# A change to a kernel

A Trainium2 kernel in Tile. Each change is traced through the code before it is run; then its result is given, and at the end why.

## The inputs

From the reference program:

~~~python
D_MODEL = 2048
BATCH = 1
SEQ = 512
DEPTH = 2
D_MIX = D_MODEL
SSD_WIDTH = D_MIX // 2
SSD_HEAD_DIM = 64
SSD_HEADS = SSD_WIDTH // SSD_HEAD_DIM
SSD_GROUPS = 2
SSD_STATE = 128
SSD_CONV = 4
SSD_CHUNK = 128
SSD_CONV_DIM = SSD_WIDTH + 2 * SSD_GROUPS * SSD_STATE
CFM_WIDTH = D_MIX // 4
CFM_KERNEL = 31
ATT_WIDTH = D_MIX // 4
ATT_HEAD_DIM = 64
ATT_V_DIM = 2 * ATT_HEAD_DIM
ATT_HEADS = ATT_WIDTH // ATT_V_DIM
Q_BLOCK = 128
ROPE_THETA = 10000.0
EPS = 1e-6
SPLIT_SIZES = (
    SSD_WIDTH,
    SSD_CONV_DIM,
    SSD_HEADS,
    CFM_WIDTH,
    CFM_WIDTH,
    CFM_WIDTH,
    ATT_HEADS * 2 * ATT_HEAD_DIM,
    ATT_HEADS * 2 * ATT_HEAD_DIM,
    ATT_HEADS * ATT_V_DIM,
    ATT_WIDTH,
)
D_IN = 6160
kernel_name = "hybrid_ssd_conformer_diffattn_parallel_heads"
_drawn_inputs = setup_inputs
def setup_inputs(seed: int = 0) -> dict:
    key = jax.random.key(seed)
    ks = jax.random.split(key, 24)
    f32 = jnp.float32
    nrm = lambda k, shape, s: jax.random.normal(k, shape, f32) * s
    u = jax.random.uniform(ks[6], (DEPTH, SSD_HEADS), f32)
    dt0 = jnp.exp(u * (math.log(0.1) - math.log(0.001)) + math.log(0.001))
    return {
        "x": nrm(ks[0], (BATCH, SEQ, D_MODEL), 1.0),
        "norm_w": 1.0 + nrm(ks[1], (DEPTH, D_MODEL), 0.02),
        "w_in": nrm(ks[2], (DEPTH, D_MODEL, D_IN), D_MODEL ** -0.5),
        "ssd_conv_w": nrm(ks[3], (DEPTH, SSD_CONV, SSD_CONV_DIM), SSD_CONV ** -0.5),
        "ssd_conv_b": nrm(ks[4], (DEPTH, SSD_CONV_DIM), 0.02),
        "ssd_dt_bias": dt0 + jnp.log(-jnp.expm1(-dt0)),
        "ssd_a_log": jnp.log(jax.random.uniform(ks[7], (DEPTH, SSD_HEADS), f32, 1.0, 16.0)),
        "ssd_d": 1.0 + nrm(ks[8], (DEPTH, SSD_HEADS), 0.1),
        "ssd_norm_w": 1.0 + nrm(ks[9], (DEPTH, SSD_WIDTH), 0.02),
        "cfm_conv_w": nrm(ks[10], (DEPTH, CFM_KERNEL, CFM_WIDTH), CFM_KERNEL ** -0.5),
        "cfm_conv_b": nrm(ks[11], (DEPTH, CFM_WIDTH), 0.02),
        "cfm_ln_w": 1.0 + nrm(ks[12], (DEPTH, CFM_WIDTH), 0.02),
        "cfm_ln_b": nrm(ks[13], (DEPTH, CFM_WIDTH), 0.02),
        "att_q_norm_w": 1.0 + nrm(ks[14], (DEPTH, ATT_HEAD_DIM), 0.02),
        "att_k_norm_w": 1.0 + nrm(ks[15], (DEPTH, ATT_HEAD_DIM), 0.02),
        "att_lambda_q1": nrm(ks[16], (DEPTH, ATT_HEAD_DIM), 0.1),
        "att_lambda_k1": nrm(ks[17], (DEPTH, ATT_HEAD_DIM), 0.1),
        "att_lambda_q2": nrm(ks[18], (DEPTH, ATT_HEAD_DIM), 0.1),
        "att_lambda_k2": nrm(ks[19], (DEPTH, ATT_HEAD_DIM), 0.1),
        "att_subln_w": 1.0 + nrm(ks[20], (DEPTH, ATT_V_DIM), 0.02),
        "w_out": nrm(ks[21], (DEPTH, D_MIX, D_MODEL), 0.5 * D_MIX ** -0.5),
    }
def setup_inputs(seed=0):
    import zlib
    import numpy as np
    out = dict(_drawn_inputs(seed))
    spreads = {}
    factors = {'norm_w': 3.501,
     'ssd_conv_b': 4.059,
     'ssd_norm_w': 5.877,
     'cfm_conv_b': 8.0,
     'cfm_ln_w': 8.0,
     'cfm_ln_b': 8.0,
     'att_q_norm_w': 8.0,
     'att_k_norm_w': 8.0,
     'att_lambda_q1': 2.979,
     'att_lambda_k1': 4.784,
     'att_lambda_q2': 6.321,
     'att_lambda_k2': 8.0,
     'att_subln_w': 8.0,
     'ssd_d': 42.695}
    for name, (base, spread) in spreads.items():
        noise = np.random.default_rng([zlib.crc32(name.encode()), seed]).standard_normal(out[name].shape)
        drawn = base * np.exp(spread * noise) if base else spread * noise
        out[name] = __import__('jax').numpy.asarray(drawn.astype(out[name].dtype))
    for name, factor in factors.items():
        out[name] = (out[name] * factor).astype(out[name].dtype)
    return out
~~~

## The kernel

This version passes the check below. Parts that the changes do not touch are left out, as marked.

~~~python
import math
from contextlib import ExitStack, nullcontext
import concourse.bass as bass
import concourse.tile as tile
from concourse import mybir
from concourse._compat import with_exitstack
F32 = mybir.dt.float32
F32R = mybir.dt.float32r
AF = mybir.ActivationFunctionType
ALU = mybir.AluOpType
AX = mybir.AxisListType
P = 128
S = 512
D = 2048
KB = D // P
DEPTH = 2
EPS = 1e-6
NEG = -1e30
LEAD = 2000
PL0, PL1, CL, QL, AL0, AL1, H0, HP, HL = 1, 2, 2, 2, 3, 1, 1, 5, 2
WARM = 2
TCUT, NPAD = (0, 7, 12, 18, 22, 26, 29, 32), 2
KORD = (0, 1, 2, 3, 6, 7, 4, 5)
CH_BC, CH_X0, CH_X1, CH_A, CH_G, CH_CZ, CH_Q, CH_K, CH_V, CH_AZ, CH_Z0, CH_Z1 = range(12)
CHUNK_COL = (2048, 1024, 1536, 2576, 3088, 3600, 4112, 4624, 5136, 5648, 0, 512)
PP_CW, PP_CB, PP_SN, PP_FW, PP_FB, PP_LW, PP_LB, PP_SL = 0, 48, 60, 68, 192, 196, 200, 204
PP_N = 205
RP_DTB, RP_AL, RP_QW, RP_KW, RP_LAM = 0, 16, 32, 96, 160
RP_N = 416
C_ID, C_TRI, C_STR, C_AM, C_ONE, C_DTS, C_ROPE = 0, 128, 256, 384, 512, 640, 656
C_N = 656 + 4 * 64
# ... lines 32 to 34 left out
):
    nc = tc.nc
    ctx_pool = lambda name, bufs, **kw: ctx.enter_context(tc.tile_pool(name=name, bufs=bufs, **kw))
    cpool = ctx_pool("const", 1)
    big = ctx_pool("big", 1)
    wraw = ctx_pool("wraw", 2)
    wsp = ctx_pool("wsp", 2)
    work = ctx_pool("work", 4)
    small = ctx_pool("small", 3)
    lay = ctx_pool("lay", 1)
# ... lines 45 to 47 left out
    V, A, G, T = nc.vector, nc.scalar, nc.gpsimd, nc.tensor
    urgent = lambda: tc.high_priority(2 * LEAD) if lead[0] else nullcontext()
    soon = lambda: tc.high_priority(LEAD)
    lead = [False]
    def rw():
        return work.tile([P, S + 4], F32, tag="rw", name="rw")[:, 0:S]
    def sa():
        return work.tile([P, S], F32, tag="sa", name="sa", bufs=3)
    def wt2():
        return work.tile([P, S], F32, tag="wT", name="wT", bufs=2)
    def psm():
        return ps_s.tile([P, S], F32, tag="ps_s", name="ps_s")
    def lt(shape, tag, dt=F32):
        return lay.tile(shape, dt, tag=tag, name=tag)
    blk = lambda n: slice(n * P, n * P + P)
    h8 = lambda ap: ap.rearrange("p (h d) -> p h d", h=8)
    v3 = lambda ap: ap.rearrange("p (a b) -> p a b", a=4)
    nwt = cpool.tile([P, DEPTH, KB], F32, name="nwt")
    cst = cpool.tile([P, C_N], F32, name="cst")
    ppt = cpool.tile([P, DEPTH, PP_N], F32, name="ppt")
    dsk = cpool.tile([P, DEPTH, 8], F32, name="dsk")
    epst = cpool.tile([P, 1], F32, name="epst")
# ... lines 70 to 74 left out
    xh = [cpool.tile([P, S], F32R, name=f"xh{k}") for k in range(KB)]
    xl = [cpool.tile([P, S], F32R, name=f"xl{k}") for k in range(KB)]
    def split(hi, lo, src):
        A.copy(hi, src)
        V.tensor_tensor(lo, src, hi.bitcast(F32), ALU.subtract)
    sqx = [None]
    def add_sq(k, src):
        if k == 0:
            sqx[0] = lt([P, S], "rb")
            A.activation(sqx[0], src, AF.Square)
        else:
            t = sa()
            A.activation(t, src, AF.Square)
            V.tensor_tensor(sqx[0], sqx[0], t, ALU.add)
    def split_scaled(hi, lo, src, scale):
        A.activation(hi, src, AF.Copy, scale=scale)
        V.scalar_tensor_tensor(lo, src, scale, hi.bitcast(F32), ALU.mult, ALU.subtract)
    def put_x(l, k, src):
        split_scaled(xh[k], xl[k], src, nwt[:, l, k:k + 1])
        add_sq(k, src)
    x1 = [dram.tile([P, S], F32, name=f"x1_{k}") for k in range(KB // 2)]
    x1t = [[dram.tile([P, S], F32, name=f"x1t_{t}_{e}") for e in range(2)] for t in range(4)]
    pace, pace_hi, evacuated = [None], [None], [None]
    def weights(src, raw=None, between=None, third=False):
        with urgent():
            if raw is None:
                raw = wraw.tile([P, 2, S], F32, tag="wraw", name="wraw")
                nc.sync.dma_start(out=raw, in_=src)
            h, lo = [big.tile([P, 2, S], F32R, tag=t3, name=n) if third else wsp.tile([P, 2, S], F32R, tag=n, name=n)
# ... lines 104 to 115 left out
    def after(n, fn):
        queue.append((clock[0] + n, fn))
    def paced(fn):
        with tc.issue_after(pace[0]):
            fn()
    def ahead(fn):
        def run():
            with soon():
                fn()
        return run
    def tick():
        clock[0] += 1
        due = [q for q in queue if q[0] <= clock[0]]
        queue[:] = [q for q in queue if q[0] > clock[0]]
        with soon():
            for _, fn in due:
                fn()
    def project(src, order, act, cm, jobs=(), pre=None):
        banks = [ps_p.tile([P, S], F32, tag="ps_p", name="ps_p") for _ in range(4)]
        N = KB // 2
        for n, kk in enumerate(order):
# ... lines 137 to 143 left out
            for j, b, m in order_jb:
# ... lines 145 to 147 left out
                ah, al = act[k]
                c = blk(b)
                w_, a_ = ((h, ah), (h, al), (lo, ah))[m] if cm else ((h, ah), (lo, ah), (h, al))[m]
                T.matmul(banks[b], w_[:, c] if cm else a_[:, c], a_ if cm else w_, start=first and m == 0, stop=last and m == 2)
# ... lines 152 to 154 left out
    def rsqrt_bcast(acc, n, tag):
        ps = psm()
        T.matmul(ps, ones, acc, start=True, stop=True)
        r = lt([P, S], tag)
        A.activation(r, ps, AF.Sqrt, scale=1.0 / n, bias=epst)
        V.reciprocal(r, r)
        return r
    with tc.high_priority(2 * LEAD):
        A.dma_start(out=nwt, in_=nw)
    z = sa()
    with tc.high_priority(2 * LEAD):
        V.memset(epst, EPS)
        A.activation(z[:, 0:1], epst, AF.Copy, scale=epst)
        V.memset(z, 0.0)
    idle = psm()
    for n in range(WARM):
        T.matmul(idle, z[:, 0:P], z, start=True, stop=True)
    def load_params():
        nc.sync.dma_start(out=cst, in_=consts)
        nc.sync.dma_start(out=ppt, in_=pp)
        for l in range(DEPTH):
            for half in range(2):
                nc.sync.dma_start(out=dsk[half * 64:half * 64 + 64, l, :], in_=dskip[l, half].partition_broadcast(64))
    first, xraw, xv = [], [], [None]
    def load_x(kk, w):
# ... lines 180 to 184 left out
        raw = None if kk else wraw.tile([P, 2, S], F32, tag="wraw", name="wraw")
        for j in range(2):
            k = 2 * kk + j
            if k < 12 and k % 2 == 0:
                xv[0] = big.tile([P, 2, S], F32, tag=f"xs{k // 2}" if k < 8 else ("vA", "vB")[(k - 8) // 2], name=f"xraw{k}")
            t = xv[0][:, k % 2, :] if k < 12 else big.tile([P, S], F32, tag=f"p{k - 12}", name=f"xraw{k}")
# ... lines 191 to 201 left out
    def dt_load(l):
        wd[0] = big.tile([P, KB, 32], F32, tag="p4", name="wd")
        V.memset(wd[0][:, :, 16:32], 0.0)
        G.dma_start(out=wd[0][:, :, 0:16], in_=w_dt[l])
        w = wd[0][:, :, 0:16]
        paced(lambda: V.tensor_tensor(w, w, nwt[:, l, :].unsqueeze(2).broadcast_to([P, KB, 16]), ALU.mult))
    def dt_mm(n, xs4, last=3):
        if n == 0:
            psd[0] = psm()
        for b in range(4):
            T.matmul(psd[0][32 * b:32 * b + 32, :], wd[0][:, 4 * n + b, :], xs4[b], start=(n == 0), stop=(n == last))
    x_mm = [lambda n=n: dt_mm(n, xraw[4 * n:4 * n + 4]) for n in range(4)]
    late = None
    for l in range(DEPTH):
        lam_init = 0.8 - 0.6 * math.exp(-0.3 * l)
        col = lambda c, l=l: ppt[:, l, c:c + 1]
        rpt = lt([P, RP_N], "rpt")
        row = lambda c, n, rpt=rpt: rpt[:, c:c + n]
        xact = [(xh[k], xl[k]) for k in range(KB)]
        def in_proj(ch, cm, jobs=(), pre=None, l=l, xact=xact, order=range(KB // 2)):
            return project([w_in[l, ch, kk] for kk in range(KB // 2)], order, xact, cm, jobs, pre)
        rstd_t = lt([P, 4], "rstd_t")
        rstd = lt([P, S], "rstd")
        def x_stats(rstd=rstd, rstd_t=rstd_t):
            ps = psm()
            T.matmul(ps, ones, sqx[0], start=True, stop=True)
            A.activation(rstd, ps, AF.Sqrt, scale=1.0 / D, bias=epst)
            V.reciprocal(rstd, rstd)
            for t in range(4):
                G.dma_start(out=rstd_t[:, t:t + 1], in_=rstd[0:1, blk(t)].rearrange("o (p q) -> o p q", q=1))
        def first_pre(kk, l=l, x_stats=x_stats):
            given = load_x(kk, w_in[l, CH_BC, kk]) if l == 0 else ()
            if l == 0 and kk == 7:
                x_stats()
            return given
        def par_load(l=l, rpt=rpt):
            nc.sync.dma_start(out=rpt, in_=rp[l].partition_broadcast(P))
        lmul = lt([P, 1], "lmul")
        def lam_job(row=row, lam_init=lam_init):
            lm = sa()[:, 0:128].rearrange("p (a d) -> p a d", a=2)
            lam = row(RP_LAM, 256).rearrange("p (a b d) -> p a b d", a=2, b=2)
            V.tensor_tensor(lm, lam[:, :, 0, :], lam[:, :, 1, :], ALU.mult)
            ls = small.tile([P, 2], F32, tag="ls", name="ls", bufs=1)
            V.tensor_reduce(ls, lm, AX.X, ALU.add)
            A.activation(ls, ls, AF.Exp)
            V.tensor_tensor(lmul, ls[:, 1:2], ls[:, 0:1], ALU.subtract)
            V.tensor_scalar(lmul, lmul, lam_init, None, ALU.subtract)
        if l == 0:
            jobs = [lambda: dt_load(0), x_mm[0], par_load, x_mm[1], lam_job, x_mm[2], lambda: None, x_mm[3]]
        else:
            jobs = late[:-1] + [lambda last=late[-1]: (last(), after(1, x_stats)), par_load, lam_job]
        banks = in_proj(CH_BC, True, jobs, first_pre, order=range(KB // 2) if l == 0 else KORD)
        lead[0] = True
        def evac(banks, pad=0, rstd=rstd):
            res = []
            with urgent():
                for b in banks:
                    t = work.tile([P, S + 4], F32, tag="rw", name="rw")
                    if pad:
                        V.memset(t[:, 0:pad], 0.0)
                    evacuated[0] = V.tensor_tensor(t[:, pad:pad + S], b, rstd, ALU.mult).ins
                    res.append(t)
            return res
        sm64 = lambda tag: lt([P, 4, 16], tag)
        dt, s1, s2, s3, a_t, acs, dec, cdec = (sm64(n) for n in ("dt", "s1", "s2", "s3", "a_t", "acs", "dec", "cdec"))
        acr = [None]
        dtr = [lt([P, S], "rc")]
        V.tensor_copy(dtr[0], psd[0])
        def dt_post(dtr=dtr, rstd_t=rstd_t, row=row, dt=dt, s1=s1, s2=s2, s3=s3, a_t=a_t):
            ps = psm()
            for t in range(4):
                T.matmul(ps[:, t * 16:t * 16 + 16], dtr[0][:, blk(t)], cst[:, C_DTS:C_DTS + 16], start=True, stop=True)
            V.tensor_tensor(dt, v3(ps[:, 0:64]), rstd_t.unsqueeze(2).broadcast_to([P, 4, 16]), ALU.mult)
            V.tensor_tensor(dt, dt, row(RP_DTB, 16).unsqueeze(1).broadcast_to([P, 4, 16]), ALU.add)
            V.scalar_tensor_tensor(s1, dt, -1.0, dt, ALU.mult, ALU.max)
            A.activation(s1, s1, AF.Exp, scale=-1.0)
            V.tensor_scalar(s2, s1, 2.0, None, ALU.add)
            V.reciprocal(s2, s2)
            V.tensor_tensor(s1, s1, s2, ALU.mult)
            V.tensor_tensor(s2, s1, s1, ALU.mult)
            V.tensor_scalar(s3, s2, 1.0 / 17.0, None, ALU.mult)
            for c in (15.0, 13.0, 11.0, 9.0, 7.0, 5.0, 3.0):
                V.scalar_tensor_tensor(s3, s3, 1.0 / c, s2, ALU.add, ALU.mult)
            V.tensor_scalar(s1, s1, 2.0, None, ALU.mult)
            V.scalar_tensor_tensor(s3, s3, 1.0, s1, ALU.add, ALU.mult)
            V.scalar_tensor_tensor(dt, dt, 0.0, s3, ALU.max, ALU.add)
            ea = lt([P, 16], "ea")
            with tc.issue_after(pace_hi[0]):
                A.activation(ea, row(RP_AL, 16), AF.Exp)
            V.scalar_tensor_tensor(a_t, dt, -1.0, ea.unsqueeze(1).broadcast_to([P, 4, 16]), ALU.mult, ALU.mult)
            after(3, dt_sums)
        def dt_sums(a_t=a_t, acs=acs, dec=dec, cdec=cdec, acr=acr):
            af = a_t.rearrange("p a b -> p (a b)")
            ps = psm()
            T.matmul(ps[:, 0:64], tri, af, start=True, stop=True)
            T.matmul(ps[:, 64:128], strict, af, start=True, stop=True)
            T.matmul(ps[:, 128:192], ones, af, start=True, stop=True)
            V.tensor_copy(acs, v3(ps[:, 0:64]))
            A.activation(dec, v3(ps[:, 64:128]), AF.Exp)
            A.activation(cdec, v3(ps[:, 128:192]), AF.Exp)
            ps = psm()
            for c in range(4):
                T.matmul(ps[0:16, blk(c)], a_t[:, c, :], tri, start=True, stop=True)
            r = lt([16, S], "rc")
            A.copy(r, ps[0:16, :])
            acr[0] = dram.tile([16, S], F32, name="acr")
            G.dma_start(out=acr[0], in_=r)
        def conv4(raw, ci, dst, col=col):
            w = lambda j: col(PP_CW + 4 * ci + j)
            with tc.issue_after(evacuated[0]):
                V.tensor_scalar(dst, raw[:, 3:3 + S], w(3), None, ALU.mult)
                for j in range(3):
                    V.scalar_tensor_tensor(dst, raw[:, j:j + S], w(j), dst, ALU.mult, ALU.add)
            A.activation(dst, dst, AF.Silu, bias=col(PP_CB + ci))
        raws = evac(banks, 3)
        bc2 = [big.tile([P, 2, S], F32, tag=t, name="bc") for t in ("vA", "vB")]
        bc = [bc2[i // 2][:, i % 2, :] for i in range(4)]
        bT, cT = bc[0:2], bc[2:4]
        jobs = [ahead(dt_post)] + [lambda i=i, raws=raws, bc=bc, conv4=conv4: conv4(raws[i], 8 + i, bc[i]) for i in range(4)]
        xs, xs2, bt_parts = [None] * 8, [None], []
        st, cbm, xdt, cb2 = [None] * 2, [None] * 2, [[None] * 4, [None] * 4], [None]
        def ssd_start(g, bT=bT, cT=cT, st=st, cbm=cbm, cb2=cb2, bt_parts=bt_parts):
            st[g] = big.tile([P, 4, S], F32, tag=("kT", "qT")[g], name=f"st{g}")
            ps = psm()
            for c in range(3):
                T.transpose(ps[:, blk(c)], bT[g][:, blk(c)], ident)
            bt_parts[:] = [lt([P, 3 * P], t, F32R) for t in ("rb", "rl")]
            split(*bt_parts, ps[:, 0:3 * P])
            ps = psm()
            for c in range(4):
                T.matmul(ps[:, blk(c)], bT[g][:, blk(c)], cT[g][:, blk(c)], start=True, stop=True)
            if g == 0:
                cb2[0] = big.tile([P, 2, S], F32, tag="tab", name="cb")
            cbm[g] = cb2[0][:, g, :]
            V.tensor_tensor(v3(cbm[g]), v3(ps), tri.unsqueeze(1).broadcast_to([P, 4, P]), ALU.mult)
        def ssd_chunk(g, c, xs=xs, st=st, xdt=xdt, dt=dt, dec=dec, cdec=cdec, bt_parts=bt_parts):
            bt8 = lambda t3: t3[:, c, 8 * g:8 * g + 8].unsqueeze(2).broadcast_to([P, 8, 64])
            ps = psm()
            for j in range(4):
                T.transpose(ps[:, blk(j)], xs[4 * g + j][:, blk(c)], ident)
            t = big.tile([P, S], F32, tag=f"p{c}", name=f"xdt{c}")
            V.tensor_tensor(h8(t), h8(ps), bt8(dt), ALU.mult)
            xdt[g][c] = t
            if c == 3:
                return
            dsx = sa()
            V.tensor_tensor(h8(dsx), h8(t), bt8(dec), ALU.mult)
            bh, bl = bt_parts
            dh, dl = [big.tile([P, S], F32R, tag=f"ca{2 * (c % 2) + n}", name="ds") for n in range(2)]
            split(dh, dl, dsx)
            def state():
                ps = psm()
                T.matmul(ps, bh[:, blk(c)], dh, start=True, stop=False)
                T.matmul(ps, bh[:, blk(c)], dl, start=False, stop=False)
                T.matmul(ps, bl[:, blk(c)], dh, start=False, stop=True)
                if c == 0:
                    A.copy(st[g][:, 0, :], ps)
                else:
                    V.tensor_tensor(h8(st[g][:, c, :]), h8(st[g][:, c - 1, :]), bt8(cdec), ALU.mult)
                    V.tensor_tensor(st[g][:, c, :], st[g][:, c, :], ps, ALU.add)
            after(CL, state)
        def ssd_pair(i, l=l, xs=xs, st=st, xdt=xdt, cbm=cbm, cT=cT, acs=acs, acr=acr):
            g, j = i // 4, i % 4
            m2 = big.tile([P, 2, S], F32, tag=("oA", "oB", "kh")[i % 3], name="m")
            ms = [m2[:, half, :] for half in range(2)]
            e = big.tile([P, S], F32, tag="p4", name="e") if i % 3 == 2 else wt2()
            for half in range(2):
                r = acr[0][2 * i + half]
                G.dma_start(out=ms[half], in_=r.partition_broadcast(P))
                G.dma_start(out=e[half * 64:half * 64 + 64, P:S], in_=r[P:S].partition_broadcast(64))
            def decays():
                for half in range(2):
                    m = ms[half]
                    with tc.issue_after(pace_hi[0]):
                        for c in range(4):
                            A.activation(m[:, blk(c)], m[:, blk(c)], AF.Relu, scale=-1.0,
                                         bias=acs[:, c, 2 * i + half:2 * i + half + 1])
                        A.activation(m, m, AF.Exp, scale=-1.0)
                    V.tensor_tensor(m, m, cbm[g], ALU.mult)
                A.activation(e[:, P:S], e[:, P:S], AF.Exp)
            def sums():
                yd = psm()
                for c in range(4):
                    for half in range(2):
                        hh = (2 * i + half) % 8 * 64
                        T.matmul(yd[half * 64:half * 64 + 64, blk(c)], xdt[g][c][:, hh:hh + 64], ms[half][:, blk(c)],
                                 start=True, stop=True)
                V.scalar_tensor_tensor(xs[i], xs[i], dsk[:, l, i:i + 1], yd, ALU.mult, ALU.add)
                yo = psm()
                for c in range(1, 4):
                    T.matmul(yo[:, blk(c)], st[g][:, c - 1, blk(j)], cT[g][:, blk(c)], start=True, stop=True)
                V.tensor_tensor(e[:, P:S], e[:, P:S], yo[:, P:S], ALU.mult)
                V.tensor_tensor(xs[i][:, P:S], xs[i][:, P:S], e[:, P:S], ALU.add)
            after(PL0, decays)
            after(PL0 + PL1, sums)
        def conv_x(i, raws, xs=xs, xs2=xs2, conv4=conv4):
            if i % 2 == 0:
                xs2[0] = big.tile([P, 2, S], F32, tag=f"xs{i // 2}", name=f"xs{i}")
            xs[i] = xs2[0][:, i % 2, :]
            conv4(raws[i % 4], i, xs[i])
        def ssd_jobs(g):
            jb = [lambda: ssd_start(g)] + [lambda c=c: ssd_chunk(g, c) for c in range(4)]
            for i in range(4 * g, 4 * g + 4):
                jb += [lambda i=i: ssd_pair(i)]
            return jb
        banks = in_proj(CH_X0, True, jobs)
        raws = evac(banks, 3)
        g0 = [lambda i=i, raws=raws: conv_x(i, raws) for i in range(4)] + ssd_jobs(0)
        banks = in_proj(CH_X1, True, g0[0:8])
        raws = evac(banks, 3)
        g1 = [lambda i=i, raws=raws: conv_x(i, raws) for i in range(4, 8)] + ssd_jobs(1)
        u, ca = [], []
        banks = in_proj(CH_A, True, g0[8:] + g1[0:4])
        with urgent():
            for i in range(4):
                t = big.tile([P, 30 + S], F32, tag=f"u{i}", name=f"u{i}")
                V.memset(t[:, 0:30], 0.0)
                V.tensor_tensor(t[:, 30:30 + S], banks[i], rstd, ALU.mult)
                u.append(t)
        banks = in_proj(CH_G, True, g1[4:])
        raws = evac(banks)
        def cfm_u(raws=raws, u=u):
            for i in range(4):
                t = raws[i][:, 0:S]
                A.activation(t, t, AF.Sigmoid)
                V.tensor_tensor(u[i][:, 30:30 + S], u[i][:, 30:30 + S], t, ALU.mult)
        def cfm_taps(i, lo, hi, u=u, ca=ca, col=col):
            w = lambda j: col(PP_FW + 31 * i + j)
            if lo == 0:
                ca.append(big.tile([P, S], F32, tag=f"ca{i}", name=f"ca{i}"))
                A.activation(ca[i], u[i][:, 30:30 + S], AF.Identity, scale=w(30), bias=col(PP_FB + i))
                lo = 1
            for j in range(lo - 1, hi - 1):
                V.scalar_tensor_tensor(ca[i], u[i][:, j:j + S], w(j), ca[i], ALU.mult, ALU.add)
        taps = [lambda i=i, lo=lo: paced(lambda: cfm_taps(i, lo, min(31, lo + 4))) for i in range(4) for lo in range(0, 31, 4)]
        def cfm_norm(ca=ca, col=col):
            mean = sa()
            V.tensor_tensor(mean, ca[0], ca[1], ALU.add)
            V.tensor_tensor(mean, mean, ca[2], ALU.add)
            V.tensor_tensor(mean, mean, ca[3], ALU.add)
            after(1, lambda: cfm_var(mean))
        def cfm_var(mean, ca=ca):
            ps = psm()
            T.matmul(ps, ones, mean, start=True, stop=True)
            mb = sa()
            A.activation(mb, ps, AF.Copy, scale=1.0 / 512)
            sqa = sa()
            for i in range(4):
                V.tensor_tensor(ca[i], ca[i], mb, ALU.subtract)
                if i == 0:
                    A.activation(sqa, ca[i], AF.Square)
                else:
                    t = sa()
                    A.activation(t, ca[i], AF.Square)
                    V.tensor_tensor(sqa, sqa, t, ALU.add)
            after(2, lambda: cfm_scale(sqa))
        def cfm_scale(sqa, ca=ca, col=col):
            rl = rsqrt_bcast(sqa, 512, "rl")
            for i in range(4):
                V.tensor_tensor(ca[i], ca[i], rl, ALU.mult)
                A.activation(ca[i], ca[i], AF.Silu, scale=col(PP_LW + i), bias=col(PP_LB + i))
        tabs = [None, None, None]
        def qk_tab(n, row=row, tabs=tabs):
            rpw = (RP_QW, RP_KW)[n]
            if n == 0:
                tabs[2] = big.tile([P, 2, 4, 4, 32], F32, tag="tab", name="tabs")
            tb = tabs[2][:, n]
            rope = cst[:, C_ROPE:C_ROPE + 256].rearrange("p (t c d) -> p t c d", t=4, c=2)
            for m_, (cs, wh) in enumerate(((0, 0), (1, 1), (0, 1), (1, 0))):
                V.scalar_tensor_tensor(tb[:, :, m_, :], rope[:, :, cs, :], (0.125, 1.0)[n],
                                       row(rpw + 32 * wh, 32).unsqueeze(1).broadcast_to([P, 4, 32]), ALU.mult, ALU.mult)
            tabs[n] = tb
        def evac_t(banks, rstd_t=rstd_t):
            res = []
            with urgent():
                for t in range(4):
                    x_ = rw()
                    A.activation(x_, banks[t], AF.Copy, scale=rstd_t[:, t:t + 1])
                    res.append(x_)
            return res
        qk = [None, None]
        def qk_norm(n, t, x_, tabs=tabs, qk=qk):
            if t == 0:
                qk[n] = big.tile([P, 4, S], F32, tag=("qT", "kT")[n], name=("qT", "kT")[n])
            sq = sa()
            A.activation(sq, x_, AF.Square)
            r = small.tile([P, 8], F32, tag="r8", name="r8")
            V.tensor_reduce(r, h8(sq), AX.X, ALU.add)
            A.activation(r, r, AF.Sqrt, scale=1.0 / 64, bias=epst)
            V.reciprocal(r, r)
            x3 = h8(x_)
            V.tensor_tensor(x3, x3, r.unsqueeze(2).broadcast_to([P, 8, 64]), ALU.mult)
            tab = lambda m_: tabs[n][:, t, m_:m_ + 1, :].broadcast_to([P, 8, 32])
            q_ = sa()
            q3, s3_ = h8(q_), h8(sq)
            lo_, hi_ = slice(0, 32), slice(32, 64)
            V.tensor_tensor(q3[:, :, lo_], x3[:, :, lo_], tab(0), ALU.mult)
            V.tensor_tensor(s3_[:, :, lo_], x3[:, :, hi_], tab(1), ALU.mult)
            V.tensor_tensor(q3[:, :, hi_], x3[:, :, hi_], tab(2), ALU.mult)
            V.tensor_tensor(s3_[:, :, hi_], x3[:, :, lo_], tab(3), ALU.mult)
            V.tensor_tensor(q3[:, :, lo_], q3[:, :, lo_], s3_[:, :, lo_], ALU.subtract)
            V.tensor_tensor(q3[:, :, hi_], q3[:, :, hi_], s3_[:, :, hi_], ALU.add)
            def turn():
                ps = psm()
                for h in range(4):
                    T.transpose(ps[:, blk(h)], q_[:, blk(h)], ident)
                A.copy(qk[n][:, :, blk(t)], v3(ps))
            after(QL, turn)
        tp = [taps[a:b] for a, b in zip(TCUT, TCUT[1:])]
        mix = lambda a, b: [x for n in range(max(len(a), len(b))) for x in
                            (a[len(a) * n // max(len(a), len(b)):len(a) * (n + 1) // max(len(a), len(b))]
                             + b[len(b) * n // max(len(a), len(b)):len(b) * (n + 1) // max(len(a), len(b))])]
        banks = in_proj(CH_Q, False, [cfm_u] + [lambda: qk_tab(0), lambda: qk_tab(1)] + tp[0])
        xq = evac_t(banks)
        banks = in_proj(CH_K, False, mix([ahead(lambda t=t, xq=xq: qk_norm(0, t, xq[t])) for t in range(4)], tp[1]))
        xk = evac_t(banks)
        v, o, o2 = [], [None] * 4, [None]
        parts = [None] * 4
        def head(h, qk=qk, parts=parts):
            for half in range(2):
                own, other = slice(half * 64, half * 64 + 64), slice(64 - half * 64, 128 - half * 64)
                q_, k_ = qk[0][own, h, :], qk[1][own, h, :]
                qs = lt([P, S], ("rb", "rl")[half], F32R)
                if half == 0:
                    kh2 = big.tile([P, 2, S], F32R, tag="kh", name="kh")
                    kl2 = big.tile([P, 2, S], F32R, tag="tab", name="kl")
                kh, kl = kh2[:, half, :], kl2[:, half, :]
                A.copy(kh[own, :], k_)
                A.copy(qs[own, :], q_)
                A.copy(kh[other, :], k_)
                V.tensor_tensor(qs[other, :], q_, qs[own, :].bitcast(F32), ALU.subtract)
                V.tensor_tensor(kl[own, :], k_, kh[own, :].bitcast(F32), ALU.subtract)
                V.tensor_tensor(kl[other, :], k_, kh[own, :].bitcast(F32), ALU.subtract)
                parts[half] = (qs, kh, kl)
        def att(qb, h, o=o, o2=o2, lmul=lmul, parts=parts):
            n, d0 = (qb + 1) * P, qb * P
            if h == 0:
                if qb % 2 == 0:
                    o2[0] = big.tile([P, 2, S], F32, tag=("oA", "oB")[qb // 2], name="o")
                o[qb] = o2[0][:, qb % 2, :]
            pt = []
            sm = small.tile([P, 2], F32, tag="sm", name="sm")
            for half in range(2):
                qs, kh, kl = parts[half]
                ps = psm()
                T.matmul(ps[:, 0:n], qs[:, d0:d0 + P], kh[:, 0:n], start=True, stop=False)
                T.matmul(ps[:, 0:n], qs[:, d0:d0 + P], kl[:, 0:n], start=False, stop=True)
                V.tensor_tensor(ps[:, d0:n], ps[:, d0:n], amask, ALU.add)
                mx = small.tile([P, 1], F32, tag="mx", name="mx")
                V.tensor_reduce(mx, ps[:, 0:n], AX.X, ALU.max, negate=True)
                p_ = big.tile([P, S], F32, tag=("p0", "p2", "p4")[(4 * h + qb) % 3] if half == 0 else ("p1", "p3")[qb % 2], name="p_")
                A.activation(p_[:, 0:n], ps[:, 0:n], AF.Exp, bias=mx, accum_out=sm[:, half:half + 1])
                pt.append(p_)
            rs = small.tile([P, 2], F32, tag="rs", name="rs", bufs=6)
            V.reciprocal(rs, sm)
            rt = small.tile([P, 1], F32, tag="rt", name="rt")
            V.scalar_tensor_tensor(rt, sm[:, 0:1], rs[:, 1:2], lmul, ALU.mult, ALU.mult)
            V.scalar_tensor_tensor(pt[0][:, 0:n], pt[1][:, 0:n], rt, pt[0][:, 0:n], ALU.mult, ALU.add)
            after(AL0, lambda: att_turn(qb, h, pt[0], rs))
        osum = lt([P, 4, 4], "osum")
        def att_turn(qb, h, w, rs):
            n = (qb + 1) * P
            ps = psm()
            for kb in range(qb + 1):
                T.transpose(ps[:, blk(kb)], w[:, blk(kb)], ident)
            wT = wt2()
            A.copy(wT[:, 0:n], ps[:, 0:n])
            after(AL1, lambda: att_o(qb, h, wT, rs))
        def att_o(qb, h, wT, rs, v=v, o=o, osum=osum):
            ps = psm()
            for kb in range(qb + 1):
                T.matmul(ps[:, 0:P], wT[:, blk(kb)], v[kb][:, blk(h)], start=(kb == 0), stop=(kb == qb))
            A.activation(o[qb][:, blk(h)], ps[:, 0:P], AF.Copy, scale=rs[:, 0:1])
            if h == 3:
                sq = sa()
                A.activation(sq, o[qb], AF.Square)
                V.tensor_reduce(osum[:, qb, :], v3(sq), AX.X, ALU.add)
                r = osum[:, qb, :]
                A.activation(r, r, AF.Sqrt, scale=1.0 / P, bias=epst)
                V.reciprocal(r, r)
                V.tensor_tensor(v3(o[qb]), v3(o[qb]), r.unsqueeze(2).broadcast_to([P, 4, P]), ALU.mult)
        def att_start():
            for h in range(4):
                after(HP * h + H0, lambda h=h: head(h))
                for qb in range(4):
                    after(HP * h + H0 + HL + qb, lambda h=h, qb=qb: att(qb, h))
        banks = in_proj(CH_V, False, mix([ahead(lambda t=t, xk=xk: qk_norm(1, t, xk[t])) for t in range(4)], tp[2]) + [att_start])
        with urgent():
            for t in range(4):
                if t % 2 == 0:
                    v2 = big.tile([P, 2, S], F32, tag=("vA", "vB")[t // 2], name="v")
# ... lines 593 to 596 left out
        def silus(raws):
            for t in raws:
                A.activation(t[:, 0:S], t[:, 0:S], AF.Silu)
        def gate(i, t, xs=xs, sqy=sqy):
            t = t[:, 0:S]
            V.tensor_tensor(xs[i], xs[i], t, ALU.mult)
            if i == 0:
                sqy[0] = lt([P, S], "rc")
                A.activation(sqy[0], xs[i], AF.Square)
            else:
                A.activation(t, xs[i], AF.Square)
                V.tensor_tensor(sqy[0], sqy[0], t, ALU.add)
        ry, yv = [None], [None]
        yact = [None] * 16
        def ssd_out(i, xs=xs, ry=ry, yact=yact, col=col, yv=yv):
            ts = [wt2(), wt2()]
            for n in range(2):
                V.scalar_tensor_tensor(ts[n], xs[i + n], col(PP_SN + i + n), ry[0], ALU.mult, ALU.mult)
            if i < 4:
                yv[0] = big.tile([P, 2, S], F32R, tag=("vA", "vB")[i // 2], name=f"ysh{i}")
            ysl = big.tile([P, 2, S], F32R, tag=f"xs{i // 2}", name=f"ysl{i}")
            for n in range(2):
                hi = yv[0][:, n, :] if i < 4 else big.tile([P, S], F32R, tag=f"p{i + n - 4}", name=f"ysh{i + n}")
                split(hi, ysl[:, n, :], ts[n])
                yact[i + n] = (hi, ysl[:, n, :])
        def ssd_rms(ry=ry, sqy=sqy):
            ry[0] = rsqrt_bcast(sqy[0], 1024, "rb")
# ... lines 624 to 627 left out
        raws = evac(banks)
        banks = in_proj(CH_AZ, False, [lambda raws=raws: silus(raws)]
                        + [lambda i=i, raws=raws: gate(4 + i, raws[i]) for i in range(4)] + tp[5] + [ssd_rms])
        yah = big.tile([P, 4, S], F32R, tag="qT", name="yah")
        yal = big.tile([P, 4, S], F32R, tag="kT", name="yal")
        zs = []
        with urgent():
            for t in range(4):
                z = rw()
                A.activation(z, banks[t], AF.Silu, scale=rstd_t[:, t:t + 1])
                zs.append(z)
        sls = lt([P, 1], "sls")
        V.tensor_scalar(sls, col(PP_SL), 1.0 - lam_init, None, ALU.mult)
        def att_out(t, zs=zs, o=o, yah=yah, yal=yal, sls=sls):
            V.tensor_tensor(zs[t], zs[t], o[t], ALU.mult)
            def turn():
                ps = psm()
                for h in range(4):
                    T.transpose(ps[:, blk(h)], zs[t][:, blk(h)], ident)
                split_scaled(yah[:, :, blk(t)], yal[:, :, blk(t)], v3(ps), sls)
            after(1, turn)
        for h in range(4):
# ... lines 650 to 653 left out
        def cfm_out(i, raws=raws, ca=ca, yact=yact):
            t = raws[i][:, 0:S]
            V.tensor_tensor(t, t, ca[i], ALU.mult)
            hi = big.tile([P, S], F32R, tag=f"u{i}", name=f"ych{i}")
            lo = big.tile([P, S], F32R, tag=f"ca{i}", name=f"ycl{i}")
            split(hi, lo, t)
            yact[8 + i] = (hi, lo)
        cjobs = [lambda raws=raws: silus(raws)] + [lambda i=i: cfm_out(i) for i in range(4)]
        k1 = lambda j: 12 + j if j < 4 else 4 + j
        def s_make(j, yact=yact, k1=k1):
            f = lambda ap: ap.bitcast(F32)
            a, b, t0, t1 = sa(), sa(), slice(0, 256), slice(256, 512)
            V.tensor_tensor(a, f(yact[j][0]), f(yact[j][1]), ALU.add)
            V.tensor_tensor(b, f(yact[k1(j)][0]), f(yact[k1(j)][1]), ALU.add)
            q = wt2()
            V.tensor_tensor(q[:, t0], b[:, t1], a[:, t1], ALU.subtract)
            V.scalar_tensor_tensor(q[:, t1], q[:, t0], -1.0, a[:, t0], ALU.mult, ALU.subtract)
            split(xh[8 + j], xl[8 + j], q)
            r = wt2()
            V.tensor_tensor(r[:, t0], a[:, t0], a[:, t1], ALU.subtract)
            V.scalar_tensor_tensor(r[:, t1], q[:, t1], -1.0, b[:, t0], ALU.mult, ALU.subtract)
            split(xh[j], xl[j], r)
        jobs = cjobs + ([lambda l=l: dt_load(l + 1)] if l < DEPTH - 1 else [])
        for dc in range(2):
            ts = []
            def res(k, ts=ts, l=l):
                t = rw()
                G.dma_start(out=t, in_=xT[k] if l == 0 else x1[k])
                ts.append(t)
# ... lines 683 to 687 left out
            for b in range(4):
                k = 4 * dc + b
                with urgent():
                    V.tensor_tensor(ts[b], ts[b], banks[b], ALU.add)
                if l == DEPTH - 1:
                    nc.sync.dma_start(out=out[k], in_=ts[b])
# ... lines 694 to 698 left out
        def load(src):
            n = raws_n[0]
            raws_n[0] += 1
            if n < 4 or n % 4 < 2:
                raw = wraw.tile([P, 2, S], F32, tag="wraw", name="wraw")
            else:
                raw = big.tile([P, 2, S], F32, tag=("vA", "vB")[n % 2], name="wraw")
            nc.sync.dma_start(out=raw, in_=src)
            return raw
        def w_first(s_):
            chain[s_] = big.tile([P, 2, S], F32, tag=("oA", "oB", "kh", "tab")[s_], name="wsum")
            nc.sync.dma_start(out=chain[s_], in_=quarter(0, 0, s_))
            return chain[s_]
        def w_add(q, e):
            def run(s_):
                raw = load(quarter(q, e, s_))
                with tc.issue_after(before[-2]):
                    V.tensor_tensor(chain[s_], chain[s_], raw, ALU.add)
                return chain[s_]
            return run
        def w_less(s_):
            raw = load(quarter(0, 0, s_))
            with tc.issue_after(before[-2]):
                V.tensor_tensor(raw, chain[s_], raw, ALU.subtract)
            return raw
        before, steps = [], [0]
        def product(src, lhs, banks, start, jobs=(), halves=False):
            for s_ in range(4):
                with urgent():
# ... lines 728 to 738 left out
                for j, t, c in jt:
                    hi, lo = lhs(2 * s_ + j, t)
                    h, wl = wt[j]
                    again = dict(skip_group_check=True) if not start else {}
                    out_ = banks[t][:, c]
                    T.matmul(out_, hi, h[:, c], start=start and s_ == 0 and j == 0, stop=False, **again)
                    T.matmul(out_, hi, wl[:, c], start=False, stop=False, **again)
                    T.matmul(out_, lo, h[:, c], start=False, stop=s_ == 3 and j == 1, **again)
                for job in jobs[len(jobs) * s_ // 4:len(jobs) * (s_ + 1) // 4]:
                    job()
        part = lambda hl, n: (hl[0][:, blk(n)], hl[1][:, blk(n)])
        slab = lambda k: (xh[k], xl[k])
        pa, pb = [[ps_p.tile([P, S], F32, tag="ps_p", name="ps_p") for _ in range(2)] for _ in range(2)]
        pc = [psm() for _ in range(2)]
        e_in = (lambda t, e: xr[t, e]) if l == 0 else (lambda t, e: x1t[t][e])
        def x_rows(tiles, t0, e):
            for n in range(2):
                G.dma_start(out=tiles[n], in_=e_in(t0 + n, e))
            return tiles
        def each(op, dst, b):
            for n in range(2):
                V.tensor_tensor(dst[n], dst[n], b[n], op)
        xk = [None] * KB
        nxt = l < DEPTH - 1
        def turn(t, e, c, xk=xk):
            ps = psm()
            for b in range(4):
                T.transpose(ps[:, blk(b)], c[:, blk(b)], ident)
            for b in range(4):
                k = 8 + 4 * e + b
                if xk[k] is None:
                    xk[k] = rw() if e else big.tile([P, S], F32, tag=f"p{b}", name=f"x1_{k}")
                with tc.issue_after(pace_hi[0]):
                    A.copy(xk[k][:, blk(t)], ps[:, blk(b)])
        def done(tiles, t0, e, l=l):
            for n in range(2):
                nc.sync.dma_start(out=out[8 + 2 * (t0 + n) + e], in_=tiles[n]) if l == DEPTH - 1 else \
                    G.dma_start(out=x1t[t0 + n][e], in_=tiles[n])
        def again(k, xk=xk):
            xp = big.tile([P, 2, S], F32, tag=f"xs{(2, 3, 0, 1)[k // 2]}", name=f"x1_{k}")
            for n in range(2):
                xk[k + n] = xp[:, n, :]
                G.dma_start(out=xp[:, n, :], in_=x1[k + n])
        def put(*ks, l=l, xk=xk):
            for k in ks:
                put_x(l + 1, k, xk[k])
        ptile = lambda n: big.tile([P, S], F32, tag=f"p{n}", name="rows")
# ... lines 786 to 789 left out
        def rows_in(key, tiles, t0, e):
            rows[key] = x_rows(tiles(), t0, e)
        def p1_copy():
            rows["p"] = [wt2(), wt2()]
            with tc.issue_after(pace_hi[0]):
                for n in range(2):
                    A.copy(rows["p"][n], pa[n])
        op = lambda o, key, b: later(lambda: each(o, rows[key], rows[b] if isinstance(b, str) else b))
        SUB, ADD = ALU.subtract, ALU.add
        turns = lambda key, t0, e: [only(lambda n=n: turn(t0 + n, e, rows[key][n])) for n in range(2)]
        seq = lambda *fns: lambda: [fn() for fn in fns]
        rows_in("21", lambda: [lt([P, S], "rl"), lt([P, S], "rc")], 2, 0)
        product(w_first, lambda j, t: part(yact[j], t), pa, True, jobs)
        product(w_add(0, 1), lambda j, t: part(slab(8 + j), t), pc, True, [
            lambda: rows_in("22", lambda: [ptile(0), ptile(1)], 2, 1), p1_copy, none, op(SUB, "22", "p")])
        product(w_add(1, 1), lambda j, t: part(slab(8 + j), 2 + t), pb, True, [
            op(SUB, "22", pc), none, lambda: rows_in("12", lambda: [ptile(2), ptile(3)], 0, 1), none])
        product(lambda s_: load(quarter(1, 1, s_)), lambda j, t: part(slab(j), 2 + t), pc, False, [
            op(SUB, "12", pb), op(SUB, "12", "p"), op(ADD, "21", "p"), none])
        product(w_less, lambda j, t: part(slab(j), t), pb, False, [
            seq(op(SUB, "12", pc), lambda: done(rows["12"], 0, 1)),
            lambda: rows_in("11", lambda: [wt2(), wt2()], 0, 0), *turns("12", 0, 1)])
        product(lambda s_: load(quarter(1, 0, s_)), lambda j, t: part(yact[k1(j)], t), pa, False, [
            seq(op(SUB, "22", pb), lambda: done(rows["22"], 2, 1), only(lambda: (again(0), again(2)))),
            none, seq(*turns("22", 2, 1)), only(later(lambda: put(0, 1)))])
        product(w_add(1, 0), lambda j, t: part(yact[k1(j)], 2 + t), pb, False, [
            seq(op(ADD, "11", pa), lambda: done(rows["11"], 0, 0)), only(later(lambda: put(2, 3))),
            *turns("11", 0, 0)], halves=not nxt)
# ... lines 818 to 850 left out
def kernel(**inputs):
# ... lines 852 to 855 left out
    L = DEPTH
# ... lines 857 to 880 left out
    }
    nc = bacc.Bacc("TRN2", target_bir_lowering=False, num_devices=1)
    args = [nc.dram_tensor(n, v.shape, mybir.dt.from_np(v.dtype), kind="ExternalInput").ap() for n, v in arrays.items()]
    out = nc.dram_tensor("out", (KB, P, S), F32, kind="ExternalOutput").ap()
# ... lines 885 to 894 left out
~~~

## The check

Each version is built for the chip and then run in the instruction-level simulator with its race detector on. The run must end, and the outputs must be finite and agree with the reference within bounds. A version can fail by a data race, a semaphore race, a deadlock, NaN or inf, wrong values, a read of memory that it has not written, or a refusal by the build. The simulator fills memory that was never written with NaN and refuses most reads of bytes that still belong to an earlier tile. Tile gives a tile its slot at its first write; tiles of one tag take their slots in the order in which the code first writes them, while other ready work may be reordered; a deadlock over slots is found when the kernel is built. The race detector takes semaphore waits and drains, with what follows from them, as order. Queue order serves between TensorE's matmuls and transposes, except in the row-tile case below; on another engine it does not order a compute instruction's write after an earlier compute instruction's read, whatever the distance. It also counts as data races, when nothing orders them, two engines on one PSUM bank and 32-partition quadrant, reads included; two matmuls from different row tiles of one tiling mode into one bank and quadrant; and two Pool instructions in which different Q7 cores both read or both write the same 16 partitions, the cores being counted from each operand's start partition. A wait on an engine's compute instruction covers its earlier compute instructions. Most reads of SBUF or PSUM bytes last written under another tensor's name are refused, padding included.

## Change 1, to the kernel above

~~~diff
--- before.py
+++ after.py
@@ -364,34 +364,33 @@
             g, j = i // 4, i % 4
             m2 = big.tile([P, 2, S], F32, tag=("oA", "oB", "kh")[i % 3], name="m")
             ms = [m2[:, half, :] for half in range(2)]
-            e = big.tile([P, S], F32, tag="p4", name="e") if i % 3 == 2 else wt2()
+            e2 = [big.tile([P, S], F32, tag="p4", name="e") if i % 3 == 2 else wt2(),
+                  big.tile([P, 30 + S], F32, tag=f"u{i % 3}", name="e")]
             for half in range(2):
-                r = acr[0][2 * i + half]
-                G.dma_start(out=ms[half], in_=r.partition_broadcast(P))
-                G.dma_start(out=e[half * 64:half * 64 + 64, P:S], in_=r[P:S].partition_broadcast(64))
+                G.dma_start(out=ms[half], in_=acr[0][2 * i + half].partition_broadcast(P))
             def decays():
                 for half in range(2):
-                    m = ms[half]
+                    m, e = ms[half], e2[half]
                     with tc.issue_after(pace_hi[0]):
+                        A.activation(e[:, P:S], m[:, P:S], AF.Exp)
                         for c in range(4):
                             A.activation(m[:, blk(c)], m[:, blk(c)], AF.Relu, scale=-1.0,
                                          bias=acs[:, c, 2 * i + half:2 * i + half + 1])
                         A.activation(m, m, AF.Exp, scale=-1.0)
                     V.tensor_tensor(m, m, cbm[g], ALU.mult)
-                A.activation(e[:, P:S], e[:, P:S], AF.Exp)
+                    V.tensor_tensor(e[:, P:S], e[:, P:S], cT[g][:, P:S], ALU.mult)
             def sums():
                 yd = psm()
                 for c in range(4):
                     for half in range(2):
                         hh = (2 * i + half) % 8 * 64
-                        T.matmul(yd[half * 64:half * 64 + 64, blk(c)], xdt[g][c][:, hh:hh + 64], ms[half][:, blk(c)],
-                                 start=True, stop=True)
+                        out_ = yd[half * 64:half * 64 + 64, blk(c)]
+                        T.matmul(out_, xdt[g][c][:, hh:hh + 64], ms[half][:, blk(c)], start=True, stop=c == 0)
+                    for half in range(2) if c else ():
+                        hh = (2 * i + half) % 8 * 64
+                        out_ = yd[half * 64:half * 64 + 64, blk(c)]
+                        T.matmul(out_, st[g][:, c - 1, hh:hh + 64], e2[half][:, blk(c)], start=False, stop=True)
                 V.scalar_tensor_tensor(xs[i], xs[i], dsk[:, l, i:i + 1], yd, ALU.mult, ALU.add)
-                yo = psm()
-                for c in range(1, 4):
-                    T.matmul(yo[:, blk(c)], st[g][:, c - 1, blk(j)], cT[g][:, blk(c)], start=True, stop=True)
-                V.tensor_tensor(e[:, P:S], e[:, P:S], yo[:, P:S], ALU.mult)
-                V.tensor_tensor(xs[i][:, P:S], xs[i][:, P:S], e[:, P:S], ALU.add)
             after(PL0, decays)
             after(PL0 + PL1, sums)
         def conv_x(i, raws, xs=xs, xs2=xs2, conv4=conv4):
~~~

### Trace

**Step 1. The diff, hunk by hunk.**
- `e` becomes `e2`, two tiles per pair. `e2[0]` keeps the old tag choice (`p4` or `wT`). `e2[1]` is `[P, 30 + S]` from `big` (one slot per tag), tag `u0`, `u1` or `u2` by `i % 3`.
- The 64-partition DMAs into `e` are gone. Only `ms[half]` is loaded.
- `decays`: `e[:, P:S] = Exp(m[:, P:S])` before the Relu overwrites `m`, then `e *= cT[g]` on VectorE.
- `sums`: the `yo` bank goes. For c = 1..3, `st` × `e2[half]` is accumulated into `yd` on top of the `xdt` × `ms` product.

**Step 2. Arithmetic of the new product.** The old code formed `st^T cT`, then multiplied by exp(acs) per head and column. `e2[half]` now holds exp(acs[t])·C[n,t] over state rows n. `st[g][:, c - 1, hh:hh + 64]` has shape [128, 64], and `e2[half][:, blk(c)]` has shape [128, 128], so the output is [64, 128]. For i = 5, half 1: hh = 11 % 8 · 64 = 192. The old `blk(j)` with j = 1 was 128..255, whose upper half starts at 192. The same columns are used.

**Step 3. Do the accumulation flags survive?** For c = 1 the order is half 0 start, half 1 start, half 0 add, half 1 add. Half 0 writes quadrants 0-1 and half 1 writes quadrants 2-3. The Trainium skill's PSUM page says a `first_mm` clears bits only in the bank and quadrants it writes, so half 1's start leaves half 0's bits set. Each add meets set bits on exactly its own columns. The next c starts after both groups are closed, and finished data is not cleared. Both matmuls use all 128 rows, so there is a single row tile. Nothing wrong here.

**Step 4. Is `m` read by the Exp before it is overwritten?** The Exp into `e` is traced before the Relu loop. Tile tracks the write after read on `m`. The DMA wrote all 512 columns of `m`. Columns 0..127 of `e` are neither written nor read, since `e2` is used only for c ≥ 1. The first-read question closes with `for half in range(2) if c else ()`.

**Step 5. Who else holds tags `u0..u2`?** The tag is shared with the padded CFM tiles: `t = big.tile([P, 30 + S], F32, tag=f"u{i}", name=f"u{i}")`, written just after `in_proj(CH_A, ...)`. The shape fits. What matters is the order.
- `g0` has 4 convs, 1 start, 4 chunks and 4 pairs, 13 jobs. `g0[8:]` is chunk 3 and pairs 0..3, run inside CH_A, before the CFM tiles are written. Pair 0 takes `u0`, pair 1 `u1`, pair 2 `u2`, pair 3 `u0`. They end at `sums`, and the CFM tiles can follow.
- `g1[4:]` is start, 4 chunks and pairs 4..7, run inside CH_G, after the CFM tiles are written. Pair 4 takes `u1`, pair 5 `u2`, pair 6 `u0`, pair 7 `u1`.

**Step 6. Pair 4 in detail.** Slot `u1` is owned by `u[1]`, first written by `V.memset(t[:, 0:30], 0.0)`. `u[1]` is still to be read and written by `cfm_u`, then read by `cfm_taps(1, ...)`. The release depends on every accessor of the tile. So pair 4's first write of `e2[1]`, the half 1 Exp, must wait for the last tap on `u[1]`. Could that just be a delay? That depends on what the taps need.

**Step 7. When can the last tap on `u[1]` run?** `taps` has 8 entries per i, so `u[1]` owns entries 8..15. `TCUT` gives tp[1] = 7..11 and tp[2] = 12..17. Entries 12..15 are traced inside `in_proj(CH_V, ...)`, each under `paced`, that is `tc.issue_after(pace[0])`. The lines that set `pace` are left out. Since `paced` holds VectorE taps, and the edge acts only on the engine of `pace[0]`, it points to a VectorE instruction for them to be held at all. A recent one of the running projection, such as a weight split, is the reading that the name and the uses support. If so, entry 15, near the middle of CH_V, follows a split that needs weight slots freed by earlier CH_V matmuls.

**Step 8. What do CH_V's matmuls need?**
- Four `ps_p` banks. PSUM has eight in all and `psm` needs its share, so CH_K's banks must be evacuated.
- `evac_t` of CH_K writes `rw` tiles, and the tag has four slots, held by `xq`.
- `xq` is freed by `qk_norm(0, ...)`, which reads `tabs`.
- `tabs` uses tag `tab`, whose slot belongs to `cb`. `cb` is read by `V.tensor_tensor(m, m, cbm[g], ALU.mult)` in pairs 4..7.
- For pair 4, half 1, that multiply follows the Relu on `m`, which must follow the Exp that reads `m` into `e2[1]`.
- That Exp waits for `u[1]`.

The cycle closes: Exp(e, pair 4) → last tap on `u[1]` → CH_V split → CH_V matmuls → CH_K evacuation → `qk_norm(0)` → `tabs` → `cb` release → Exp(e, pair 4).

**Step 9. Does it depend on one tap's position?** Pair 5 takes `u2`. `u[2]` owns entries 16..23, and 18..23 belong to tp[3] and tp[4], past the CH_V jobs. Meanwhile the `v` tiles that evacuate CH_V use tags `vA`/`vB`, held by `bc`. `cT[1]` lives in `vB` and is now read by pair 5's `V.tensor_tensor(e[:, P:S], e[:, P:S], cT[g][:, P:S], ALU.mult)`, which itself waits for `u[2]`. CH_V cannot leave its banks, so later projections and their paced taps do not start. This second ring is independent of the first and again rests only on pacing. In addition `qk[0]` has tag `qT`, held by `st[1]`, which `sums` of pairs 4..7 reads.

**Step 10. Can the scheduler reorder its way out?** Moving pair 4's `e2` ahead of `u[1]` would break the order of first writes within tag `u1`. Moving the taps earlier would break the pacing edge. Neither is permitted.

**Step 11. Remaining places.** Removing the DMAs takes no wait that another reader used. VectorE reads `cT` and `e` from SBUF starting at partition 0, which is legal. Growth is nil, because the `u` tags already have this size.

**Step 12. Weighing.** The arithmetic and PSUM groups hold. The borrowed tags `u0..u2` are free for pairs 0..3 but occupied for pairs 4..7, and the CFM taps that would free them are paced behind projections that themselves wait for those pairs. The one uncertainty is the unprinted setting of `pace`: without pacing, the taps could run early and the wait would only be long. The forecast is a slot deadlock found at build.

Verdict before the run: it deadlocks (chance of passing: 5 in 100).

### Result

The version deadlocked.

~~~text
DeadlockException: Deadlock detected!
Tile sls_10697 (needed by I-10698, InstTensorScalarPtr from kernel.py::639) is waiting for a slot of tag 'sls' (without tag= or offset=, a tile's tag is its name) of pool 'lay' (bufs=1); all of that tag's slots are held by sls_4586.
Tile rpt_6301 (needed by I-6619, InstDMACopy from kernel.py::238) is waiting for a slot of tag 'rpt' (without tag= or offset=, a tile's tag is its name) of pool 'lay' (bufs=1); all of that tag's slots are held by rpt_147.
Tile tabs_2190 (needed by I-2191, InstTensorScalarPtr from kernel.py::470) is waiting for a slot of tag 'tab' of pool 'big' (bufs=1); all of that tag's slots are held by cb_1079.
Tile m_2041 (needed by I-2044, InstDMACopy from kernel.py::370) is waiting for a slot of tag 'oB' of pool 'big' (bufs=1); all of that tag's slots are held by m_1934.
Tile e_1936 (needed by I-1953, InstActivation from kernel.py::375) is waiting for a slot of tag 'u1' of pool 'big' (bufs=1); all of that tag's slots are held by u1_1663.
Tile e_1987 (needed by I-2004, InstActivation from kernel.py::375) is waiting for a slot of tag 'u2' of pool 'big' (bufs=1); all of that tag's slots are held by u2_1666.
Tile e_2038 (needed by I-2088, InstActivation from kernel.py::375) is waiting for a slot of tag 'u0' of pool 'big' (bufs=1); all of that tag's slots are held by u0_1660.
Tile wh_2197 (needed by I-2199, InstActivation from kernel.py::111) is waiting for a slot of tag 'wh' (without tag= or offset=, a tile's tag is its name) of pool 'wsp' (bufs=2); all of that tag's slots are held by wh_2060, wh_2146.
Tile wraw_2300 (needed by I-2301, InstDMACopy from kernel.py::102) is waiting for a slot of tag 'wraw' (without tag= or offset=, a tile's tag is its name) of pool 'wraw' (bufs=2); all of that tag's slots are held by wraw_2195, wraw_2261.
If the tiles on a line above must be live at the same time, raise bufs= for their tag or give some of them another tag.
[cut]
~~~

## Trying a fix

Steps 5 to 8 found it: `e_1936`, `e_1987` and `e_2038` wait on `u1_1663`, `u2_1666` and `u0_1660`, and `tabs_2190` on `cb_1079`. `e2[1]` needs tags free for both groups: `ca0` to `ca3`, between the `ds` tiles and `cfm_taps`' tiles.

~~~diff
--- before.py
+++ after.py
@@ -366,5 +366,5 @@
             ms = [m2[:, half, :] for half in range(2)]
             e2 = [big.tile([P, S], F32, tag="p4", name="e") if i % 3 == 2 else wt2(),
-                  big.tile([P, 30 + S], F32, tag=f"u{i % 3}", name="e")]
+                  big.tile([P, S], F32, tag=f"ca{i % 4}", name="e")]
             for half in range(2):
                 G.dma_start(out=ms[half], in_=acr[0][2 * i + half].partition_broadcast(P))
~~~

Pairs 0 to 3 follow group 0's `ds` tiles, whose state products need no pair. Pairs 4 to 7 follow group 1's and precede the CFM accumulators, so the waits run forward. Pair 7 writes `ca3` long before the fourth accumulator. Tile sizes stay within the tags. What remains is a fault that the deadlock hid, such as the interleaved groups in `yd`; their quadrants are disjoint, as in `dt_mm`, so that risk is small. Chance of passing: 88 in 100.

The patched version passed the check.

The run confirms that the waits on `u0` to `u2` are gone and the check finds no second fault; the patched version was not run on a chip. The try's order of first writes on `ca0` to `ca3` also rests on when `project` runs the jobs and the queued `decays`, which is in lines left out. The patch cures the fault for the check and keeps the whole change. It adds waits: group 1's `ds` tiles now wait for the `sums` of pairs 0 to 3, and `ca[0]` to `ca[3]` for those of pairs 4 to 7. Calling `wt2()` for both halves is another place, untested, with tighter order between pairs.

## Why change 1 failed

The rule, from the check and the message: a tile takes its slot at its first write, in code order per tag, and the next tile of a one-slot tag waits until every access to the holder is done. That wait can end only if none of those accesses depends on the waiting tile.

Before the change, `e` came from `p4` or `wT`, which no CFM tile uses, so no pair waited for a tap. Which edges hold the taps rests on the unprinted lines that set `pace`, so that part of the circle is only likely.

On a chip. The build stops while the instructions are being ordered, so no program exists and nothing reaches a chip.

The trace in hindsight. The forecast was right. Steps 5 and 6 decided it: pairs 4 to 7 borrow the `u` tags after the CFM tiles are written. The message lists three of these waits; of pair 7 it shows only `m_2041`, waiting for `oB`, which pair 4's `m_1934` holds. Recounts hold: 13 jobs in `g0`, 8 tap entries per tile, tp[2] = 12..17, 18..23 in tp[3] and tp[4].

Steps 7 to 9 rest on the unprinted setting of `pace`. They close the ring at CH_V, whereas the message already shows `wh_2197`, next after `tabs_2190` of CH_Q, without a slot. The result settles that the wait never ends and confirms the `cb` and `tab` link. It does not show the CH_K, `vB` or `qT` links. The second ring of step 9 starts from the `u2` wait, which the patched version removes as well.

To carry over. When a temporary borrows a one-slot tag, list for every loop trip which tile holds the tag at that point in code order, and whether any access to that tile depends, through data, slots or an ordering edge, on the temporary.
